# A change to a kernel

A Trainium2 kernel in raw Bass. Each change is traced through the code before it is run; then its result is given, and at the end why.

## The inputs

From the reference program:

~~~python
D_MODEL = 1024
BATCH = 1
SEQ = 512
DEPTH = 1
MIX_WIDTH = D_MODEL
NSA_WIDTH = MIX_WIDTH // 2
NSA_HEAD_DIM = 64
NSA_HEADS = NSA_WIDTH // NSA_HEAD_DIM
NSA_KV_HEADS = 2
NSA_GROUP = NSA_HEADS // NSA_KV_HEADS
NSA_KV_WIDTH = NSA_KV_HEADS * NSA_HEAD_DIM
CMP_STRIDE = 16
CMP_BLOCK = 2 * CMP_STRIDE
CMP_HIDDEN = 4 * NSA_HEAD_DIM
SEL_BLOCK = 64
N_SELECT = 16
WINDOW = 512
Q_BLOCK = 128
FORCED_SCORE = 1.0e4
MLSTM_WIDTH = MIX_WIDTH - NSA_WIDTH
MLSTM_HEADS = 4
MLSTM_V_DIM = MLSTM_WIDTH // MLSTM_HEADS
MLSTM_QK_DIM = MLSTM_V_DIM // 2
MLSTM_QK_WIDTH = MLSTM_HEADS * MLSTM_QK_DIM
MLSTM_CHUNK = 64
CONV_WIDTH = 4
REL_BUCKETS = 32
REL_MAX_DISTANCE = 128
MEM_TOKENS = 256
XATTN_HEADS = 4
XATTN_HEAD_DIM = D_MODEL // XATTN_HEADS
D_FF = -(-8 * D_MODEL // (3 * 256)) * 256
NORM_EPS = 1e-6
NEG_INF = -1.0e30
IN_WIDTH = sum(IN_SIZES)
IN_OFFSETS = tuple(int(o) for o in np.cumsum(IN_SIZES)[:-1])
DEPTH_2 = 2
N_A = DEPTH_2 // 2
N_B = DEPTH_2 - N_A
N_HEADS = 16
def setup_inputs(seed=0):
    out = dict(first_inputs(seed))
    for name, value in second_inputs(seed + 1).items():
        if name != "x":
            out[name + "_2"] = value
    return out
def setup_inputs(seed=0):
    import zlib
    import numpy as np
    out = dict(_drawn_inputs(seed))
    spreads = {}
    factors = {'cmp_pos_k': 8.0,
     'cmp_pos_v': 6.615,
     'conv_b': 5.522,
     'mlstm_norm': 3.57,
     'mix_norm_post': 3.404,
     'xattn_norm_pre': 4.263,
     'mem_norm': 2.747,
     'xattn_norm_post': 4.194,
     'ffn_norm_pre': 3.757,
     'ffn_norm_post': 5.925,
     'ffn1_norm_2': 8.0,
     'mix_norm_2': 8.0,
     'ffn2_norm_2': 8.0,
     'conv_b_pw1_2': 59.51,
     'conv_b_dw_2': 53.205,
     'conv_ln_g_2': 45.592,
     'conv_ln_b_2': 64.0,
     'conv_b_pw2_2': 61.584,
     'kv_norm_2': 26.468,
     'final_norm_2': 8.698}
    for name, (base, spread) in spreads.items():
        noise = np.random.default_rng([zlib.crc32(name.encode()), seed]).standard_normal(out[name].shape)
        drawn = base * np.exp(spread * noise) if base else spread * noise
        out[name] = __import__('jax').numpy.asarray(drawn.astype(out[name].dtype))
    for name, factor in factors.items():
        out[name] = (out[name] * factor).astype(out[name].dtype)
    return out
~~~

## The kernel

This version passes the check below. Parts that the changes do not touch are left out, as marked.

~~~python
import concourse.bass as bass
import numpy as np
from concourse import mybir
from contextlib import ExitStack
P = 128
D, S, MEM, DFF = 1024, 512, 256, 2816
HALF = 256
KC = D // P
FC = DFF // P
TB = S // P
DH = 64
NCMP = S // 16 - 1
GW = 2 * NCMP + 2
TAPS = 31
PAD = TAPS - 1
PIECES = [(c, 0, S) for c in range(KC - 1)] + [(KC - 1, h * S // 2, S // 2) for h in range(2)]
SHARES = [(7, 11, 13)] * (KC - 2) + [(10, 8, 13)] + [(13, 6, 12), (13, 8, 10)]
# ... lines 18 to 36 left out
ML_ROW = 2 * S + 2 * P
# ... lines 38 to 50 left out
UNIT = KC * P
RING = 4
# ... lines 53 to 55 left out
CONV_UNITS = {"gu0": 12, "gu1": 12, "dn1": KC, "gu2": 8, "dn2": KC, "gu3": 0, "dn3": KC, "gu4": 8}
PAIRS = [(n, (2 * FC - c) // 2 if n[0] == "g" else KC // 2) for n, c in CONV_UNITS.items()]
SLABS = ("dn1", "dn2", "dn3")
TAIL = {"dn1": "dt1", "dn2": "dt2", "dn3": "dt3"}
LEAD_CHUNKS, TAIL_AT = 8, 16
TAIL_CHUNKS = FC - TAIL_AT
# ... lines 62 to 66 left out
BLOCK = 4 * P
# ... lines 68 to 74 left out
STAGES = [("in", 32, 24), ("out", 8, 8), ("xkv", 16, 16), ("xq", 8, 8), ("xo", 8, 8),
          ("gu0", 44, 12), ("dn0", 24, 8), ("gu1", 44, 12), ("dn1", 16, 16), ("dt1", 8, 8), ("pw1", 16, 16),
          ("pw2", 8, 8), ("gu2", 44, 8), ("dn2", 16, 16), ("dt2", 8, 8), ("kv", 16, 16), ("gu3", 44, 0),
          ("dn3", 16, 16), ("dt3", 8, 8), ("q", 8, 8), ("o", 8, 8), ("gu4", 44, 8), ("dn4", 24, 8)]
OPERANDS = [("mix", 8), ("cmp", 2), ("nsa", 4), ("ml", 4), ("mem", 8), ("xq", 8), ("xo", 8),
            ("gu0", 16), ("gu1", 16), ("pw1", 8), ("pw2", 2 * len(LN_GROUPS)), ("gu2", 8), ("kv", 8),
            ("q", 8), ("o", 8), ("gu4", 8)]
WHOLE = {"post_x": 4, "post_ffn": 7}
NORMS = [("mix", 8, 7, 1), ("mem", 8, 9, 1), ("post_mix", 8, 9, 1), ("xq", 8, 0, 1), ("post_x", 12, 13, 2), ("gu0", 0, 0, 1),
         ("post_ffn", 9, 10, 2), ("gu1", 0, 0, 1), ("pw1", 8, 9, 1), ("ln_0", 0, 0, 2), ("ln_1", 0, 0, 2), ("gu2", 8, 9, 1),
         ("kv", 8, 9, 1), ("q", 8, 9, 1), ("gu4", 8, 9, 1), ("final", 9, 8, 2)]
# ... lines 86 to 88 left out
GU_BANKS = {"gu0": ((1, 2, 3, 4), (0, 5, 6, 7), (4, 5, 6, 7)), "gu1": ((0, 1, 2, 3), (4, 5, 6, 7), (4, 5, 6, 7)),
            "gu2": ((0, 1, 2, 3), (4, 5, 6, 7)), "gu4": ((0, 1, 2, 3), (4, 5, 6, 7))}
# ... lines 91 to 98 left out
def starts(sizes):
    found, at = {}, 0
    for name, size, *_ in sizes:
        found[name], at = at, at + size
    return found, at
U0, UNITS = starts(STAGES)
B0, _ = starts([(n, b) for n, _, b in STAGES])
UEND = {n: U0[n] + k for n, k, _ in STAGES}
BEND = {n: B0[n] + b for n, _, b in STAGES}
R0, _ = starts(OPERANDS)
SQ0, _ = starts([(n, sq) for n, sq, _, _ in NORMS])
# ... lines 110 to 115 stand in the diff
PARTED0, _ = starts([(f, LEAD_CHUNKS + TAIL_CHUNKS if f"dn{f}" in SLABS else FC) for f in range(5)])
SPLIT0, _ = starts([(n, NPAIRS[n] // 2 - 1 if n in NPAIRS else 0) for n, _, _ in STAGES])
NORM, _ = starts([(n, stats) for n, _, _, stats in NORMS])
# ... lines 119 to 128 left out
        self.eng, self.sem, self.base, self.n = eng, sem, 0, 0
# ... lines 130 to 142 left out
def block_program(nc, t, out):
    f32, f32r = mybir.dt.float32, mybir.dt.float32r
    ALU, ACT, AX = mybir.AluOpType, mybir.ActivationFunctionType, mybir.AxisListType
    mult, add, sub, amax, amin = ALU.mult, ALU.add, ALU.subtract, ALU.max, ALU.min
    ctx = ExitStack()
    with ctx:
        def held(stack):
            return lambda name, width, dt=f32: stack.enter_context(nc.sbuf_tensor(name, [P, width], dt))
        sb = held(ctx)
        def sem(name):
            return ctx.enter_context(nc.semaphore(name))
        def dram(name, shape):
            return nc.dram_tensor(name, shape, f32).ap()
        with ExitStack() as h:
            w_raw, s_raw = held(h)("w_raw", RING * UNIT), held(h)("s_raw", RING * UNIT)
# ... lines 158 to 181 left out
        with ExitStack() as ph:
# ... lines 183 to 186 left out
            qk, mo, gsb = p("qk", 4 * S), p("mo", 4 * S), p("gsb", S)
            gate, kc = p("gate", TB * 24), p("k_cmp", NCMP + 1)
            ml_col = p("ml_col", 2 * 4 * TB)
            cmp_h, cmp_w2, gbias = p("cmp_h", 4 * GW), p("cmp_w2", 4 * DH), p("gbias", 2)
            with ExitStack() as q:
# ... lines 192 to 199 left out
                onehot, r_bias = qk[:, 0:S + 8], mo[:, 0:HBM_BIAS]
# ... lines 201 to 204 left out
            with ExitStack() as q:
                p2 = held(q)
                decay, weight_sum = p2("decay", 4 * ML_ROW), p2("weight_sum", 4 * S)
# ... lines 208 to 232 left out
        stab_dram = dram("ml_stabilizer", (4, S))
# ... lines 234 to 251 left out
        conv_in, gates_in, gates_turned = (sem(n) for n in ("conv_in", "gates_in", "gates_turned"))
        gathered, hid_bias, hid_act, cmp_proj, cmp_out = (sem(n) for n in ("gathered", "hid_bias", "hid_act", "cmp_proj", "cmp_out"))
# ... lines 254 to 261 stand in the diff
        c_half, c_half_out = sem("c_half"), sem("c_half_out")
        c_glu, c_diag, c_pe, c_taps, c_product_made, c_product_used, c_conv, c_cent, c_norm, c_acc_made, c_sq, c_sums = (
            sem("c_" + n) for n in ("glu", "diag", "pe", "taps", "product_made", "product_used", "conv", "cent", "norm", "acc_made",
# ... lines 265 to 269 left out
        mix_r_made, mix_spread, xq_summed = sem("mix_r_made"), sem("mix_spread"), sem("xq_summed")
        s_v, s_vout, s_qk, s_kept, s_taken, s_scan, s_wt, s_turned, s_wT_made, s_pv, s_const = (
            sem("st_" + n) for n in ("v", "vout", "qk", "kept", "taken", "scan", "wt", "turned", "wT_made", "pv", "const"))
# ... lines 273 to 280 stand in the diff
            at = (s % 4) * 2 * S + half * S
            return n_p[:, at:at + n]
        def nsa_col(kind, s, half):
# ... lines 284 to 288 left out
        def stick_pair(tile, slot, n, row=S, at=0):
            return tile[:, slot * 2 * row:(slot + 1) * 2 * row].rearrange("p (h n) -> p h n", n=row)[:, :, at:at + n]
        def cut(tile, k, w=S):
            return tile[:, bass.ds(k * w, w)]
        def col(name, c=0):
            return vec[:, bass.ds(c + VEC[name], 1)]
# ... lines 295 to 298 left out
        ml_rows = [sq[0:4, 0:S], g_raw[0:4, 0:S], sq[0:4, S:2 * S], acc[0:4, :], t0[0:4, :], t1[0:4, :]]
        stab, stab_masked = ml_space[:, 12 * S:16 * S], ml_space[:, 4 * S:8 * S]
        def ml_decay(i, half):
            pair, kb = ML_ITEMS[i]
            at = (2 * pair + half) * ML_ROW + ML_AT[kb]
            return decay[:, at:at + S - kb * P]
        def ml_both(i):
            pair, kb = ML_ITEMS[i]
            both_rows = decay[:, 2 * pair * ML_ROW:(2 * pair + 2) * ML_ROW].rearrange("p (h n) -> p h n", n=ML_ROW)
# ... lines 308 to 355 left out
        def block_of(tile, s, b, n=1):
            at = 2 * s * UNIT + b * BLOCK
            return tile[:, at:at + n * BLOCK]
# ... lines 359 to 419 left out
        def _(sp):
            def load_x(i):
                sp.dma_start(cut(x, i, 2 * S), t["x"][:, 2 * i:2 * i + 2].rearrange("p c n -> p (c n)")).then_inc(x_in[i], 16)
            load_x(0)
            sp.dma_start(vec[:], t["vectors"]).then_inc(vec_in, 16)
            def load(slot, src, q):
                u = 4 * q + slot
                if not (isinstance(q, int) and u < RING):
                    sp.wait_ge(w_lo_made, u - 3)
                width = src.shape[-1]
                sp.dma_start(w_raw[:, slot * UNIT:slot * UNIT + width], src).then_inc(raw_in[slot], 16)
            def flat(w):
                return w.rearrange("u p k n -> u p (k n)")
            def stage(name, w):
                w = flat(w)
                q0 = U0[name] // RING
                for it in rounds(sp, w.shape[0] // RING):
                    for j in range(RING):
                        load(j, w[bass.ds(RING * it + j, 1)].rearrange("u p n -> (u p) n"), q0 + it)
            def stage_pairs(name, w):
                w = flat(w)
                n0 = CONV_UNITS[name]
                def block(u):
                    return w[bass.ds(u, 1)].rearrange("u p n -> (u p) n")
                for u in range(n0 + 4):
                    load(u % RING, block(u), (U0[name] + u) // RING)
                def load_pairs(it):
                    for s in range(2):
                        g, u = PAIR0[name] + 2 * it + s, n0 + 4 * it + 2 * s
                        gate, up = block(u), block(u + 1)
                        sp.wait_ge(w_lo_made, U0[name] + u - 2)
# ... lines 451 to 456 stand in the diff
                        sp.dma_start(block_of(w_raw, s, 2), up[:, 0:BLOCK]).then_inc(raw_in[2 * s + 1], 16)
                for it in range(1, NPAIRS[name] // 2):
                    load_pairs(it)
            def stage_down(name, w, pairs):
                w = flat(w)
                q0 = U0[name] // RING
                g_end = PAIR0[pairs] + NPAIRS[pairs]
                for it in rounds(sp, KC // 4, peel=1):
                    for j in range(12):
                        if isinstance(it, int) and it == 0 and j < RING:
                            sp.wait_ge(pair_used, 6 * (g_end - 2 + j // 2) + 4 + j % 2)
                        k0, kn = DN_KS[j % 3]
                        src = w[bass.ds(4 * it + j // 3, 1), :, k0 * P:(k0 + kn) * P].rearrange("u p n -> (u p) n")
                        load(j % RING, src, q0 + 3 * it + j // RING)
            def stage_slabs(name, w, pairs):
# ... lines 472 to 474 left out
                def behind(pairs, j):
                    sp.wait_ge(pair_used, 6 * (PAIR0[pairs] + NPAIRS[pairs] - 2 + j // 2) + 4 + j % 2)
# ... lines 477 to 480 left out
                for p in (2, 3):
                    s, g, u = p % 2, PAIR0[name] + p, KC + 2 * p
                    first, second = part(2 * p, 1), part(2 * p + 1, 1)
                    sp.wait_ge(w_lo_made, U0[name] + u - 2)
                    sp.dma_start(block_of(w_raw, s, 3), second[:, BLOCK:2 * BLOCK]).then_inc(raw_in[2 * s + 1], 16)
                    sp.wait_ge(pair_used, 6 * (g - 2) + 1)
                    sp.dma_start(block_of(w_raw, s, 0), first[:, 0:BLOCK]).then_inc(raw_in[2 * s], 16)
                    sp.wait_ge(pair_used, 6 * (g - 2) + 4)
                    sp.dma_start(block_of(w_raw, s, 1), first[:, BLOCK:2 * BLOCK]).then_inc(raw_in[2 * s], 16)
                    sp.wait_ge(pair_used, 6 * (g - 2) + 5)
                    sp.dma_start(block_of(w_raw, s, 2), second[:, 0:BLOCK]).then_inc(raw_in[2 * s + 1], 16)
# ... lines 492 to 496 left out
            for r, (kind, n) in enumerate(IN_ORDER):
# ... lines 498 to 504 left out
                if r == 2:
                    sp.dma_start(cst[:], t["consts"]).then_inc(cst_in, 16)
# ... lines 507 to 510 left out
            stage_pairs("gu0", t["w_gu0"])
            stage_down("dn0", t["w_dn0"], "gu0")
# ... lines 513 to 523 left out
            def fetch(p):
                sp.wait_ge(spilled[p % 2], 16 * (8 + p // 2 + 1))
                if p >= 2:
                    sp.wait_ge(s_qk, 4 * (p - 1))
                    sp.wait_ge(s_v, p - 1)
# ... lines 529 to 538 left out
        def _(pe):
# ... lines 540 to 599 left out
            def gu_row(name):
                pe.wait_ge(gu_diag, 1 + ("gu0", "gu1").index(name))
# ... lines 602 to 690 left out
            def strassen(name, f):
                n0, n = CONV_UNITS[name], NPAIRS[name]
                for it in range(n // 2):
                    for s in range(2):
# ... lines 695 to 724 left out
                        product(s, "S3", "T3", "Z", False, False).then_inc(pair_used, 1)
                        pe.wait_ge(pair_lo, 4 * g + 4)
                        moved("B22")
                        product(s, "S4", "B22", "Y", False, True).then_inc(pair_used, 1)
            def pairs_left(name, f):
                return lambda: last_product(name, f, NPAIRS[name] - 1, 1)
            def slab_last(name, p, s):
# ... lines 732 to 735 left out
                product(s, "A22", "T4", "Z", False, True, True).then_inc(w_used, 2)
            def slab_pairs(name):
                for p in range(NPAIRS[name]):
# ... lines 739 to 745 left out
                    product(s, "A11", "B11", "X", True, False, True).then_inc(pair_used, 1)
# ... lines 747 to 750 left out
                    product(s, "S1", "T1", "W", True, True, True).then_inc(pair_used, 1)
# ... lines 752 to 755 left out
                    product(s, "S2", "T2", "Y", False, False, True).then_inc(pair_used, 1)
                    moved("B21")
                    product(s, "A12", "B21", "X", False, True, True).then_inc(pair_used, 1)
# ... lines 759 to 761 left out
                    product(s, "S3", "T3", "Z", False, False, True).then_inc(pair_used, 1)
                    pe.wait_ge(pair_lo, 4 * g + 4)
                    moved("B22")
                    product(s, "S4", "B22", "Y", False, True, True).then_inc(pair_used, 1)
# ... lines 766 to 826 left out
            def in_values(idx):
# ... lines 828 to 834 left out
                if idx == 4:
                    pe.wait_ge(m_colout, 1)
# ... lines 837 to 877 left out
                    nc.tensor.matmul(bank[2 * (s % 2) + half][:, 0:nsa_n(s)], qT[rs, c * S + qb * P:c * S + (qb + 1) * P],
                                     (kS, kW)[br - 1][rs, 0:nsa_n(s)], start=True, stop=True).then_inc(n_qk, 1)
            w2 = lambda w, f: cmp_w2[:, (2 * w + f) * DH:(2 * w + f + 1) * DH]
# ... lines 881 to 887 stand in the diff
                                                skip_group_check=True)
                last.then_inc(cmp_proj, 1)
            def cmp_values():
# ... lines 891 to 903 left out
            def gate_columns():
                pe.wait_ge(m_row, 1)
                for r, row in enumerate((ml_rows[0], ml_rows[3])):
                    for k in range(TB):
                        at = 3 * P + 4 * (TB * r + k)
                        last = nc.tensor.transpose(bank[7][:, at:at + 4], row[:, k * P:(k + 1) * P], ident[0:4, 0:4])
                last.then_inc(m_col, 1)
# ... lines 911 to 929 left out
            pe.wait_ge(pad_done, 1)
# ... lines 931 to 995 left out
            def nsa_values(s):
# ... lines 997 to 999 left out
                if s == 0:
                    pe.wait_ge(m_colout, 1)
# ... lines 1002 to 1017 left out
            def ml_scores(i):
                pair, kb = ML_ITEMS[i]
                if i >= 2:
                    pe.wait_ge(m_weight, i - 1)
# ... lines 1022 to 1029 left out
                last.then_inc(m_qk, 1)
            def ml_values(i):
                pair, kb = ML_ITEMS[i]
                pe.wait_ge(m_weight, i + 1)
# ... lines 1034 to 1042 left out
                last.then_inc(m_pv, 1)
# ... lines 1044 to 1244 left out
            def ln_sums(i):
                m = LN_ORDER[i]
                _, at, n = PIECES[m]
# ... lines 1248 to 1444 left out
        def _(act):
# ... lines 1446 to 1646 left out
            def post_tile(norm, src, dst, gain, c, half=None):
# ... lines 1648 to 1650 left out
                nc.scalar.activation(dst[:, c * S + at:c * S + at + n], src[:, 0:n], ACT.Copy,
                                     scale=col(gain, c)).then_inc(yb_late if half else evacuated, 1)
# ... lines 1653 to 1656 left out
            def operand_pair(post, base, gain, half, p):
                act.wait_ge(posted, base + 4 * half + p + 1)
                for c in (2 * p, 2 * p + 1):
                    nc.scalar.activation(half_of(h_hi, c, half), half_of(x, c, half), ACT.Copy, scale=col(gain, c)).then_inc(op_hi, 1)
# ... lines 1661 to 1664 left out
            def mix_high(c):
                act.wait_ge(x_in[c // 2], 16)
                nc.scalar.activation(cut(h_hi, c), cut(x, c), ACT.Copy, scale=col("mix_norm_pre", c)).then_inc(op_hi, 1)
# ... lines 1668 to 1671 left out
            act.wait_ge(bias_fill, 1)
# ... lines 1673 to 1701 left out
            for r, (kind, n) in enumerate(IN_ORDER):
# ... lines 1703 to 1712 left out
                if kind == "block" and 14 <= n < 18:
                    act.wait_ge(conv_in, n - 13)
                    nc.scalar.activation(cut(qk, n - 14), cut(qk, n - 14), ACT.Silu, bias=col("conv_b", n - 14)).then_inc(acted_mix, 1)
# ... lines 1716 to 1720 left out
                if (kind, n) == ("block", 20):
                    act.wait_ge(k_add, 4)
                    nc.scalar.activation(cmp_p, cmp_p, ACT.Exp).then_inc(k_exp, 1)
                    act.wait_ge(m_abs, 2)
                    steps.done(nc.scalar.activation(ml_rows[4], ml_rows[4], ACT.Exp, scale=-1.0))
                    nc.scalar.activation(ml_rows[4], ml_rows[4], ACT.Ln, bias=const("one", 4)).then_inc(m_soft, 1)
# ... lines 1727 to 1731 left out
                    nc.scalar.activation(pT_cmp[:], banks[1][:, S:3 * S], ACT.Copy).then_inc(n_pT, 1)
                    hidden(1)
            def ml_decays(i):
# ... lines 1735 to 1741 stand in the diff
                    dst, a = ml_decay(i, half), ml_col[:, 4 * kb + hd:4 * kb + hd + 1]
                    at = hd * S + kb * P
                    last = nc.scalar.activation(dst[:, 0:P], stab_masked[:, at:at + P], ACT.Exp, bias=a)
                    if kb < 3:
                        last = nc.scalar.activation(dst[:, P:S - kb * P], stab[:, at + P:(hd + 1) * S], ACT.Exp, bias=a)
                last.then_inc(m_decay, 1)
# ... lines 1748 to 1782 left out
            nc.scalar.activation(floor_2[:], ml_col[:, 4 * TB:8 * TB], ACT.Exp, scale=2.0).then_inc(m_floor, 1)
            for pair in range(2):
                act.wait_ge(m_pv, 4 * pair + 4)
# ... lines 1786 to 1801 left out
            for u in range(16):
# ... lines 1803 to 1806 left out
                if u - 1 in MIX_POSTS:
# ... lines 1808 to 1814 left out
                    nc.scalar.activation(cut(h_hi, c), cut(x, c), ACT.Copy, scale=col("xattn_norm_pre", c)).then_inc(op_hi, 1)
# ... lines 1816 to 1858 left out
            def second_half(name, post, base, gain):
# ... lines 1860 to 1864 left out
                act.wait_ge(gu_r_made, 1 + ("gu0", "gu1").index(name))
# ... lines 1866 to 1870 left out
                act.wait_ge(gu_spread, 1 + ("gu0", "gu1").index(name))
# ... lines 1872 to 1899 left out
            def products(m, i0, i1):
                c, _, width = PIECES[m]
# ... lines 1902 to 2075 left out
            for half in range(2):
# ... lines 2077 to 2080 left out
                for p in range(4):
                    act.wait_ge(last_out, KC * half + 2 * p + 2)
                    act.dma_start(pair_of(out, p, half), pair_of(x, p, half)).then_inc(out_done, 16)
            act.wait_ge(out_done, 16 * KC)
        @block.vector
        def _(dve):
# ... lines 2087 to 2095 left out
            def lo_part(operand, c, gain, src=x, hi=h_hi, lo=h_lo, n=S):
# ... lines 2097 to 2100 left out
                else:
                    V.scalar_tensor_tensor(cut(lo, c, n), cut(src, c, n), col(gain, c), hi_c, mult, sub).then_inc(op_lo, 1)
# ... lines 2103 to 2126 left out
                        dve.wait_ge(w_used, U0[name] + per * it + j + 1)
                        result(it, j)
            def raw(s, name_w, n=1):
# ... lines 2130 to 2135 stand in the diff
                    if name_w == "S1":
                        for slot in (2 * s, 2 * s + 1):
# ... lines 2138 to 2149 stand in the diff
                        V.tensor_tensor(raw(s, "S4"), raw(s, "A12"), raw(s, "S2"), add).then_inc(pair_sum, 1)
            def low_a(name, p, s):
                dve.wait_ge(pair_sum, 4 * (PAIR0[name] + p) + 4)
                dve.wait_ge(pair_hi, 3 * (PAIR0[name] + p) + 1)
                V.tensor_tensor(block_of(w_below, s, 0, 2), raw(s, "A11", 2), block_of(w_hi, s, 0, 2).bitcast(f32), sub).then_inc(pair_lo, 1)
            def low_s12(name, p, s):
                dve.wait_ge(pair_hi, 3 * (PAIR0[name] + p) + 2)
                V.tensor_tensor(block_of(w_lo, s, 0, 2), raw(s, "S1", 2), extra_of(s, 0, 2).bitcast(f32), sub).then_inc(pair_lo, 1)
            def low_a22(name, p, s):
                if p >= 2:
                    dve.wait_ge(w_used, U0[name] + CONV_UNITS[name] + 2 * p - 2)
                dve.wait_ge(pair_hi, 3 * (PAIR0[name] + p) + 3)
                V.tensor_tensor(pair_low(s, "A22"), raw(s, "A22"), pair_high(s, "A22").bitcast(f32), sub).then_inc(w_lo_made, 2)
            def low_s3(name, p, s):
                V.tensor_tensor(pair_low(s, "S3"), raw(s, "A21"), pair_high(s, "S3").bitcast(f32), sub).then_inc(pair_lo, 1)
            def low_s4(name, p, s):
                dve.wait_ge(w_hi_made, U0[name] + CONV_UNITS[name] + 2 * p + 2)
                V.tensor_tensor(pair_low(s, "S4"), raw(s, "S4"), pair_high(s, "S4").bitcast(f32), sub).then_inc(pair_lo, 1)
            def top(name, p, s):
                dve.wait_ge(pair_used, 6 * (PAIR0[name] + p) + 6)
                dve.wait_ge(seeded, 3 * (PAIR0[name] + p) + 2)
                V.tensor_tensor(pair_bank(s, "Y"), pair_bank(s, "Y"), cut(sq, s, HALF), add).then_inc(top_made, 1)
                V.tensor_tensor(pair_bank(s, "W"), pair_bank(s, "Z"), cut(sq, s, HALF), add).then_inc(top_made, 1)
            def gate_up(name, f, norm, gain, down, posted_first=False):
                n0, n = CONV_UNITS[name], NPAIRS[name]
# ... lines 2175 to 2187 left out
                def normed(*cs):
                    for c in cs:
# ... lines 2190 to 2192 left out
                        V.scalar_tensor_tensor(to, both(cut(x, c)), col(gain, c), both(rB[:]), mult, mult).then_inc(t_raw, 1)
# ... lines 2194 to 2215 left out
                def a_part(*cs):
                    for c in cs:
# ... lines 2218 to 2220 left out
                        elif c >= LOW_CHUNKS:
                            dve.wait_ge(pair_used, 6 * (PAIR0[name] + n))
# ... lines 2223 to 2293 left out
            def slabs(name, f, operand, gain):
                tail, n = TAIL[name], NPAIRS[name]
                def lead_out(c):
                    dve.wait_ge(w_used, U0[name] + c + 1)
                    V.scalar_tensor_tensor(cut(x, c), bank[c][:], 0.5, cut(x, c), mult, add).then_inc(evacuated, 1)
# ... lines 2299 to 2366 left out
                for c in range(KC):
# ... lines 2368 to 2371 left out
                    V.scalar_tensor_tensor(cut(x, c), bank[c % 4][:], 0.5, cut(x, c), mult, add).then_inc(evacuated, 1)
                    lo_part(operand, c, gain)
            def down(name, operand, gain, by=0.5):
                def result(it, j):
                    if j % 3 == 2:
                        c = 4 * it + j // 3
                        V.scalar_tensor_tensor(cut(x, c), bank[j // 3][:], by, cut(x, c), mult, add).then_inc(evacuated, 1)
# ... lines 2379 to 2383 left out
            def post_chunk(c, yb, gain):
                dst = (t0, t1)[c % 2]
                steps.done(V.scalar_tensor_tensor(dst[:], cut(yb, c), col(gain, c), rB[:], mult, mult))
                V.tensor_tensor(cut(x, c), cut(x, c), dst[:], add).then_inc(posted, 1)
# ... lines 2388 to 2390 left out
            def post_pair(norm, yb, made, half, p):
# ... lines 2392 to 2397 left out
                V.tensor_tensor(pair_of(x, p, half), pair_of(x, p, half), dst, add).then_inc(posted, 1)
# ... lines 2399 to 2403 left out
            def add_squares(norm, half, p):
# ... lines 2405 to 2408 left out
                else:
                    dve.wait_ge(x_summed, i)
                    V.tensor_tensor(cut(sq_x, half), cut(sq_x, half), cut(sq, 1), add).then_inc(x_summed, 1)
            def post_halves(norm, yb, made, name, gain, splits):
# ... lines 2413 to 2437 left out
                dve.wait_ge(gu_r_copied, 1 + ("gu0", "gu1").index(name))
# ... lines 2439 to 2444 left out
            def mix_add(c):
# ... lines 2446 to 2448 left out
                V.tensor_tensor(acc[:], cut(sq, 0) if c == 1 else acc[:], cut(sq, c % 2), add).then_inc(summed, 1)
            V.memset(r_bias[:, 0:P], NEG).then_inc(bias_fill, 1)
            V.memset(u_pad[:], 0.0).then_inc(pad_done, 1)
            V.memset(g_raw[:], 0.0).then_inc(pad_done, 1)
# ... lines 2453 to 2470 left out
            def gates_by_token():
                dve.wait_ge(gates_turned, 1)
                V.tensor_copy(gate[:], bank[7][:, 2 * P:2 * P + TB * 24]).then_inc(gates_part, 1)
                dve.wait_ge(gates_part, 1)
                g0 = gate[:, 0:24].rearrange("p (h r) -> p h r", r=3)[:, :, 0]
                V.tensor_scalar(g0, g0, const("has_block"), None, mult)
            def hidden_bias(w):
                dve.wait_ge(hid_turned, w + 1)
# ... lines 2479 to 2485 stand in the diff
                steps.done(V.tensor_scalar(row(0), row(0), bi, None, add))
                steps.done(V.tensor_scalar(row(1), row(1), bf, None, add))
                V.scalar_tensor_tensor(row(4), row(1), -1.0, row(1), mult, amax).then_inc(m_abs, 1)
                V.memset(row(5), 0.0).then_inc(m_abs, 1)
            def gate_rows_2():
                dve.wait_ge(m_soft, 1)
                dve.wait_ge(m_abs, 2)
                steps.done(V.scalar_tensor_tensor(row(1), row(1), 0.0, row(4), amin, sub))
                steps.done(V.tensor_tensor_scan(row(2), row(1), row(5), 0.0, add, amin))
                steps.done(V.tensor_copy(row(1), row(2)))
                steps.done(V.tensor_tensor(row(0), row(0), row(1), sub))
                steps.done(V.tensor_tensor_scan(row(2), row(0), row(0), 0.0, amax, amax))
                steps.done(V.scalar_tensor_tensor(row(3), row(1), -1.0, row(2), mult, sub))
                V.tensor_scalar(row(2), row(2), -1.0, None, mult).then_inc(m_row, 1)
# ... lines 2500 to 2503 left out
            def cmp_values_in():
                V.tensor_reduce(of_group[:], ident.rearrange("p (c j) -> p c j", j=32), AX.X, add).then_inc(k_group, 1)
# ... lines 2506 to 2519 left out
            def cmp_add():
# ... lines 2521 to 2523 left out
                for half in range(2):
# ... lines 2525 to 2527 left out
                    for qb in range(TB):
                        n = 8 * qb + 7
                        last = V.tensor_tensor(dst[:, qb, :, 0:n], scores[:, qb, :, 0:n], bias[:, :, 0:97 + P * qb:16][:, :, ::-1], add)
# ... lines 2531 to 2535 left out
            def cmp_scale():
                dve.wait_ge(k_exp, 1)
                steps.done(V.tensor_reduce(total, blocks, AX.X, add))
# ... lines 2539 to 2550 left out
            def nsa_add(s):
                c, qb, br = NSA_ITEMS[s]
                n = nsa_n(s)
                for half in range(2):
# ... lines 2555 to 2558 left out
                    V.tensor_tensor_reduce(nsa_p(s, half, n), bank[2 * (s % 2) + half][:, 0:n], toep[:, h * S:h * S + n][:, ::-1], -1.0, 3.0e38,
                                           add, amin, nsa_col(0, s, half)).then_inc(n_add, 1)
# ... lines 2561 to 2572 left out
            dve.wait_ge(pad_done, 2)
            V.tensor_tensor(cmp_fold[:], const("ident", P, 0, GW), const("ident", P, GW, P), add).then_inc(fold_made, 1)
            i = 0
            for r, (kind, n) in enumerate(IN_ORDER):
# ... lines 2577 to 2594 left out
                elif n < 6:
# ... lines 2596 to 2601 left out
                    for par in range(2):
                        for head in range(2):
                            s4 = t0[head * DH:(head + 1) * DH, :].rearrange("p (ch m e) -> p e m ch", e=2, m=8)[:, par]
                            for late in range(2):
                                V.tensor_copy(g[par * DH:(par + 1) * DH, 8 * late:8 * late + 8, head * NCMP:(head + 1) * NCMP],
                                              s4[:, :, late:late + NCMP]).then_inc(gather_part, 1)
                    V.tensor_copy(g[:, :, 2 * NCMP:2 * NCMP + 1],
                                  vec[:, VEC["pos_k"] + 16 * w:VEC["pos_k"] + 16 * w + 16].unsqueeze(2)).then_inc(gather_part, 1)
                    dve.wait_ge(gather_part, 9 * (w + 1))
# ... lines 2611 to 2817 left out
            def taps(m, n0, n1):
                c = PIECES[m][0]
                p, q, _ = SHARES[m]
# ... lines 2821 to 2851 left out
            for it in range(KC // 2):
                for j in range(4):
# ... lines 2854 to 2882 left out
                    if j % 2:
                        c = 2 * it + j // 2
                        dve.wait_ge(acted, ACTED0["pw1"] + c + 1)
                        V.scalar_tensor_tensor(conv_tap(c, PAD), t1[:], col("b_pw1", c), t0[:], add, mult).then_inc(c_glu, 1)
# ... lines 2887 to 2954 left out
            def result(name, operand, gain, bias, ready=0, places=None):
                def after(it, j):
                    c = 4 * it + j
                    b = places[it][j] if places else j
                    V.scalar_tensor_tensor(cut(x, c), bank[b][:], 0.0 if bias is None else col(bias, c), cut(x, c), add, add).then_inc(evacuated, 1)
# ... lines 2960 to 2974 left out
            gate_up("gu3", 3, None, "ffn1_1", "dn3")
# ... lines 2976 to 3013 left out
            result("o", "gu4", "ffn2_1", None, 4, O_BANKS)
            gate_up("gu4", 4, "gu4", "ffn2_1", "dn4")
            down("dn4", "final", None)
            split("dn4", 1, 12, 11)
            for half in range(2):
# ... lines 3019 to 3022 left out
                V.scalar_tensor_tensor(half_of(x, KC - 1, half), bank[3 + half][:, 0:HALF], 0.5, half_of(x, KC - 1, half), mult,
                                       add).then_inc(evacuated, 1)
                half_factor("final", half)
                dve.wait_ge(half_spread, 5 + half)
                for c in range(KC):
                    V.scalar_tensor_tensor(half_of(x, c, half), half_of(x, c, half), col("final_norm", c), bank[(7, 0)[half]][:, 0:HALF],
                                           mult, mult).then_inc(last_out, 1)
        @block.gpsimd
# ... lines 3031 to 3038 stand in the diff
                    pool.wait_ge(stat_done, NORM[name])
                G.memset(acc[:, 0:n], 0.0).then_inc(summed, 1)
                for c in range(chunks):
                    pool.wait_ge(squared, SQ0[name] + c + 1)
                    pool.wait_ge(summed, base + c + 1)
                    G.tensor_tensor(acc[:, 0:n], acc[:, 0:n], sq[:, (c % 2) * S:(c % 2) * S + n], add).then_inc(summed, 1)
            def sum_post(name):
# ... lines 3046 to 3048 left out
                for half in (None, 0, 1):
                    for c in range(WHOLE[name]) if half is None else range(WHOLE[name], KC):
                        cols = slice(0, S) if half is None else tokens(half)
                        pool.wait_ge(squared, SQ0[name] + i + 1)
# ... lines 3053 to 3058 stand in the diff
            pool.wait_ge(bias_out, 16)
# ... lines 3060 to 3070 stand in the diff
            pool.wait_ge(m_pv, 8)
            pool.dma_start(mem[:], t["mem"].rearrange("p c n -> p (c n)")).then_inc(mem_in, 16)
# ... lines 3073 to 3079 stand in the diff
                for i in range(1, SHARES[m][1]):
                    n = PRODUCT0[m] + i
                    if i > 1:
# ... lines 3083 to 3086 left out
                    G.tensor_tensor(acc_m, cut(c_product, (n - 1) % 4)[:, 0:width] if i == 1 else acc_m, cut(c_product, n % 4)[:, 0:width],
                                    add).then_inc(c_product_used, 2 if i == 1 else 1)
# ... lines 3089 to 3091 left out
                    G.tensor_tensor(acc_m, acc_m, ln_s[:, at:at + width], sub).then_inc(c_acc_made, 1)
                if m == 3:
                    for first in range(2):
# ... lines 3095 to 3103 stand in the diff
    "mem_norm": "mem_norm", "xattn_norm_post": "xattn_norm_post", "ffn_norm_pre": "ffn_norm_pre",
    "ffn_norm_post": "ffn_norm_post", "kv_norm": "kv_norm_2", "final_norm": "final_norm_2", "b_dw": "conv_b_dw_2",
    "ln_g": "conv_ln_g_2", "ln_b": "conv_ln_b_2", "b_pw2": "conv_b_pw2_2", "conv_b": "conv_b", "mlstm_norm": "mlstm_norm",
# ... lines 3107 to 3122 left out
def constants():
# ... lines 3124 to 3135 left out
    return np.ascontiguousarray(np.concatenate([made[n] for n, _ in CONSTS], axis=1), dtype=np.float32)
# ... lines 3137 to 3189 left out
~~~

## The check

Each version is built for the chip and then run in the instruction-level simulator with its race detector on. The run must end, and the outputs must be finite and agree with the reference within bounds. A version can fail by a data race, a semaphore race, a deadlock, NaN or inf, wrong values, a read of memory that it has not written, or a refusal by the build. The simulator fills memory that was never written with NaN and refuses most reads of bytes that still belong to an earlier tile.

## Change 1, to the kernel above

~~~diff
--- before.py
+++ after.py
@@ -110,6 +110,7 @@
 ACTED0, _ = starts([("gu0", FC), ("gu1", FC), ("pw1", KC + 1), ("gu2", FC), ("gu3", FC), ("gu4", FC)])
 SUM0, _ = starts([(n, sums) for n, _, sums, _ in NORMS])
 PAIR0, _ = starts(PAIRS)
+S1_0, _ = starts([(n, k - 2 if n[0] == "g" else 0) for n, k in PAIRS])
 NPAIRS = dict(PAIRS)
 T_RAW0, _ = starts([(n, 12 if n[0] == "g" else 4) for n, _ in PAIRS])
 T_PART0, _ = starts([(n, 7) for n, _ in PAIRS])
@@ -254,8 +255,8 @@
         n_qk, n_add, n_exp, n_scaled, n_turned, n_pT, n_pv = (sem("nsa_" + n) for n in ("qk", "add", "exp", "scaled", "turned", "pT", "pv"))
         k_qk, k_clear, k_add, k_exp, k_group = (sem("cmp_" + n) for n in ("qk", "clear", "add", "exp", "group"))
         hid_turned, hid_rows, fold_made = sem("hid_turned"), sem("hid_rows"), sem("cmp_fold_made")
-        m_row, m_col, m_colout, m_stab_out, m_stab_in, m_masked, m_floor, m_qk, m_decay, m_weight, m_added, m_pv = (
-            sem("ml_" + n) for n in ("row", "col", "colout", "stab_out", "stab_in", "masked", "floor", "qk", "decay", "weight", "added", "pv"))
+        m_row, m_col, m_colout, m_stab_moved, s1_base, m_masked, m_floor, m_qk, m_decay, m_weight, m_added, m_pv = (
+            sem("ml_" + n) for n in ("row", "col", "colout", "stab_moved", "s1_base", "masked", "floor", "qk", "decay", "weight", "added", "pv"))
         m_h, m_sq, m_ms, m_var, m_root = (sem("ml_" + n) for n in ("h", "sq", "ms", "var", "root"))
         m_soft, m_inv, m_factor = sem("ml_soft"), sem("ml_inv"), sem("ml_factor")
         x_qk, x_max, x_exp, x_scaled, x_turned, x_pT, x_pv = (sem("x_" + n) for n in ("qk", "max", "exp", "scaled", "turned", "pT", "pv"))
@@ -273,8 +274,8 @@
         pair_hi, pair_lo, pair_sum, pair_used = (sem("pair_" + n) for n in ("hi", "lo", "sum", "used"))
         seeded, top_made = sem("pair_seeded"), sem("pair_top_made")
         t_raw, t_hi, t_lo = sem("t_raw"), sem("t_hi"), sem("t_lo")
-        last_out, out_done, w2_in = sem("last_out"), sem("out_done"), sem("w2_in")
-        gb_in, bias_fill, pad_done, gather_part, gates_part, m_abs = (sem(n) for n in ("gb_in", "bias_fill", "pad_done", "gather_part", "gates_part", "ml_abs"))
+        last_out, out_done, cmp_in = sem("last_out"), sem("out_done"), sem("cmp_in")
+        s1_in, bias_fill, pad_done, gather_part, gates_part, m_abs = (sem(n) for n in ("s1_in", "bias_fill", "pad_done", "gather_part", "gates_part", "ml_abs"))
         def nsa_n(s):
             return P * (NSA_ITEMS[s][1] + 1)
         def nsa_p(s, half, n):
@@ -451,6 +452,8 @@
                         sp.dma_start(block_of(w_raw, s, 3), up[:, BLOCK:2 * BLOCK]).then_inc(raw_in[2 * s + 1], 16)
                         sp.wait_ge(pair_used, 6 * (g - 2) + 1)
                         sp.dma_start(block_of(w_raw, s, 0), gate[:, 0:BLOCK]).then_inc(raw_in[2 * s], 16)
+                        sp.wait_ge(pair_used, 6 * (g - 2) + 2)
+                        sp.dma_start(block_of(s_raw, s, 0), up[:, 0:BLOCK]).then_inc(s1_base, 16)
                         sp.wait_ge(pair_used, 6 * (g - 2) + 4)
                         sp.dma_start(block_of(w_raw, s, 1), gate[:, BLOCK:2 * BLOCK]).then_inc(raw_in[2 * s], 16)
                         sp.wait_ge(pair_used, 6 * (g - 2) + 5)
@@ -881,7 +884,7 @@
             def cmp_keys():
                 hid = lambda f, h: cmp_h[:, f * GW + h * NCMP:f * GW + (h + 1) * NCMP]
                 pe.wait_ge(hid_act, 2)
-                pe.wait_ge(w2_in, 16)
+                pe.wait_ge(cmp_in, 32)
                 for h in range(2):
                     for f in range(2):
                         last = nc.tensor.matmul(bank[7][h * DH:(h + 1) * DH, 0:NCMP], w2(0, f), hid(f, h), start=f == 0, stop=f == 1,
@@ -1735,7 +1738,7 @@
                 pair, kb = ML_ITEMS[i]
                 if i == 0:
                     act.wait_ge(m_colout, 1)
-                    act.wait_ge(m_stab_in, 16)
+                    act.wait_ge(m_stab_moved, 32)
                     act.wait_ge(m_masked, 4 * TB)
                 for half in range(2):
                     hd = 2 * pair + half
@@ -2130,6 +2133,8 @@
                 if name_w in ("S1", "S2", "S4"):
                     return block_of(s_raw, s, ("S1", "S2", "S4").index(name_w), n)
                 return block_of(w_raw, s, ("A11", "A12", "A21", "A22").index(name_w), n)
+            def by_dma(name, p):
+                return name[0] == "g" and p >= 2
             def sums(name, p, s, turn, *names):
                 g = PAIR0[name] + p
                 for name_w in names:
@@ -2138,12 +2143,16 @@
                             dve.wait_ge(raw_in[slot], 16 * ((U0[name] + CONV_UNITS[name]) // RING + SPLIT0[name] + 2 * turn + 1))
                         if p == 0:
                             dve.wait_ge(w_used, U0[name] + CONV_UNITS[name] - 2)
-                        V.tensor_tensor(raw(s, "S1"), raw(s, "A21"), raw(s, "A22"), add).then_inc(pair_sum, 1)
+                        if by_dma(name, p):
+                            dve.wait_ge(s1_in, 16 * (S1_0[name] + p - 1))
+                        else:
+                            V.tensor_tensor(raw(s, "S1"), raw(s, "A21"), raw(s, "A22"), add).then_inc(pair_sum, 1)
                     elif name_w == "S3":
-                        dve.wait_ge(pair_sum, 4 * g + 1)
-                        V.tensor_tensor(raw(s, "A21"), raw(s, "A11"), raw(s, "A21"), add).then_inc(pair_sum, 1)
+                        if not by_dma(name, p):
+                            dve.wait_ge(pair_sum, 4 * g + 1)
+                        V.tensor_tensor(raw(s, "A21"), raw(s, "A11"), raw(s, "A21"), add).then_inc(pair_sum, 2 if by_dma(name, p) else 1)
                     elif name_w == "S2":
-                        dve.wait_ge(pair_sum, 4 * g + 1)
+                        dve.wait_ge(pair_sum, 4 * g + (2 if by_dma(name, p) else 1))
                         V.tensor_tensor(raw(s, "S2"), raw(s, "S1"), raw(s, "A11"), add).then_inc(pair_sum, 1)
                     else:
                         dve.wait_ge(pair_sum, 4 * g + 3)
@@ -2479,7 +2488,7 @@
                 V.tensor_copy(cmp_h[:, 2 * w * GW:(2 * w + 2) * GW], bank[4][:, 2 * w * GW:(2 * w + 2) * GW]).then_inc(hid_bias, 2)
             row = lambda k: ml_rows[k]
             def gate_rows_1():
-                dve.wait_ge(gb_in, 16)
+                dve.wait_ge(cmp_in, 32)
                 bi, bf = gbias[0:4, 0:1], gbias[0:4, 1:2]
                 steps.done(V.tensor_copy(row(0), gsb[MI:MI + 4, :]))
                 steps.done(V.tensor_copy(row(1), gsb[MF:MF + 4, :]))
@@ -3031,8 +3040,8 @@
         def _(pool):
             G = nc.gpsimd
             pool.dma_start(onehot[0:32, 0:S + 8], t["onehot_rel"]).then_inc(rel_in, 16)
-            pool.dma_start(cmp_w2[:], t["cmp_w2"]).then_inc(w2_in, 16)
-            pool.dma_start(gbias[0:4, :], t["gate_bias"]).then_inc(gb_in, 16)
+            pool.dma_start(cmp_w2[:], t["cmp_w2"]).then_inc(cmp_in, 16)
+            pool.dma_start(gbias[0:4, :], t["gate_bias"]).then_inc(cmp_in, 16)
             def sum_chunks(name, n=S, chunks=KC):
                 base = SUM0[name]
                 if NORM[name]:
@@ -3053,6 +3062,12 @@
                         pool.wait_ge(summed, SUM0[name] + i + 1)
                         G.tensor_tensor(acc[:, cols], acc[:, cols], sq[:, 0:cols.stop - cols.start], add).then_inc(summed, 1)
                         i += 1
+            def first_sums(name, w):
+                w = w.rearrange("u p k n -> u p (k n)")
+                for p in range(2, NPAIRS[name]):
+                    up = w[CONV_UNITS[name] + 2 * p + 1]
+                    pool.wait_ge(s1_base, 16 * (S1_0[name] + p - 1))
+                    pool.dma_start(block_of(s_raw, p % 2, 0), up[:, BLOCK:2 * BLOCK], accum_op=add).then_inc(s1_in, 16)
             pool.wait_ge(bias_sb, 1)
             pool.wait_ge(bias_fill, 1)
             pool.dma_start(bias_dram, r_bias[0:8, :]).then_inc(bias_out, 16)
@@ -3060,11 +3075,11 @@
             pool.dma_start(toep[:].rearrange("p (h n) -> p h n", n=S),
                            bass.AP(tensor=bias_dram.tensor, offset=1, ap=[[1, P], [HBM_BIAS, 8], [1, S]])).then_inc(toep_in, 16)
             pool.wait_ge(m_row, 1)
-            pool.dma_start(stab_dram, ml_rows[2]).then_inc(m_stab_out, 16)
-            pool.wait_ge(m_stab_out, 16)
+            pool.dma_start(stab_dram, ml_rows[2]).then_inc(m_stab_moved, 16)
+            pool.wait_ge(m_stab_moved, 16)
             pool.wait_ge(w_used, UEND["in"])
-            pool.dma_start(stab, bass.AP(tensor=stab_dram.tensor, offset=0, ap=[[0, P], [1, 4 * S]])).then_inc(m_stab_in, 16)
-            pool.wait_ge(m_stab_in, 16)
+            pool.dma_start(stab, bass.AP(tensor=stab_dram.tensor, offset=0, ap=[[0, P], [1, 4 * S]])).then_inc(m_stab_moved, 16)
+            pool.wait_ge(m_stab_moved, 32)
             for k in range(4 * TB):
                 pool.wait_ge(n_add, 2 * (8 + k))
                 G.tensor_tensor(stab_masked[:, k * P:(k + 1) * P], stab[:, k * P:(k + 1) * P], const("not_after"), add).then_inc(m_masked, 1)
@@ -3073,7 +3088,9 @@
             sum_chunks("mem", MEM)
             sum_chunks("post_mix")
             sum_post("post_x")
+            first_sums("gu0", t["w_gu0"])
             sum_post("post_ffn")
+            first_sums("gu1", t["w_gu1"])
             sum_chunks("pw1")
             for m, (_, at, width) in enumerate(PIECES):
                 acc_m = cut(c_acc, m % 2)[:, 0:width]
@@ -3095,9 +3112,12 @@
                         pool.wait_ge(ln_first, 1)
                         G.tensor_tensor(cut(cv, first), cut(cv, first), ln_s[:], sub).then_inc(c_cent, 1)
             sum_chunks("gu2")
+            first_sums("gu2", t["w_gu2"])
             sum_chunks("kv")
+            first_sums("gu3", t["w_gu3"])
             sum_chunks("q")
             sum_chunks("gu4")
+            first_sums("gu4", t["w_gu4"])
             sum_chunks("final", chunks=KC - 1)
 _VECTORS = {
     "mix_norm_pre": "mix_norm_pre", "mix_norm_post": "mix_norm_post", "xattn_norm_pre": "xattn_norm_pre",
~~~

### Trace

1. The hunks, in order.
 - `S1_0`: new offset table, k-2 per "g" entry of `PAIRS`, 0 for slabs.
 - Semaphores: `m_stab_out` and `m_stab_in` become `m_stab_moved`; `w2_in` and `gb_in` become `cmp_in`; `s1_base` and `s1_in` are new.
 - `load_pairs`: an SP DMA of `up[:, 0:BLOCK]` into `s_raw` block 0 of side s, +16 on `s1_base`.
 - `cmp_keys` and `gate_rows_1` wait `cmp_in` 32; `ml_decays` waits `m_stab_moved` 32.
 - `sums`: for "g" stages with p >= 2, S1 becomes a wait on `s1_in`; S3 adds 2 to `pair_sum`; S2 waits 4g+2.
 - Pool: the two small loads share `cmp_in`; `first_sums` issues accumulating DMAs; the stabilizer pair shares one semaphore; five calls of `first_sums` are placed.

2. `cmp_in`. Pool issues `cmp_w2` and `gbias`, each +16. Both consumers wait for 32, the entire total, so no wait can be met by a mixture that leaves either load unfinished. Closed.

3. `m_stab_moved`. The first DMA brings 16; `pool.wait_ge(m_stab_moved, 16)` stands before the second is issued, so the two are never in flight together. The ScalarE wait and Pool's own wait are 32. Closed.

4. Arithmetic of `S1_0`. With D_FF = 2816, FC = 22. gu0 and gu1 have (44-12)/2 = 16 pairs, so 14 DMA sums each; gu2 and gu4 have 18, so 16; gu3 has 22, so 20. `load_pairs` runs it = 1 to NPAIRS/2-1, which is p = 2 to n-1: the same count as `range(2, NPAIRS[name])`. For gu0, p = 2 waits 16, p = 3 waits 32, the last p = 15 waits 14*16 = 224. For gu1, `S1_0` = 14 and p = 2 waits 240. Producers and waiters agree in count.

5. Values. `raw` maps A21 to w_raw block 2, loaded from `up[:, 0:BLOCK]`, and A22 to block 3, loaded from `up[:, BLOCK:2*BLOCK]`. The base is A21 and the accumulated part is A22, so S1 = A21 + A22. In Pool the unit is `CONV_UNITS[name] + 2*p + 1`; in SP it is u+1 with u = n0 + 4*it + 2*s = n0 + 2p. They match. A BLOCK is 512 columns, a unit is 1024; both ends are f32. An accumulating DMA must be issued from GpSimd, as the Trainium skill's DMA page states, and it is. Legal.

6. Does the base overwrite S1 of pair g-2 too early? It waits `pair_used` 6*(g-2)+2, the completion of the product on S1 and T1. The low part of S1 is made by `low_s12` and feeds that product. S2 sits in block 1, and S4 reads A12 and S2, not block 0. S2 itself read S1 before `low_s12` took both blocks. PE's own waits before that product are left out, but the order of use agrees. No overwrite is shown.

7. `pair_sum`. Per pair the original gives 4: S1, S3, S2, S4. With DMA, S3 gives 2, then S2 and S4 one each: still 4. S4 waits 4g+3 and `low_a` 4g+4, both reachable. S2's wait for 4g+2 needs S3 issued earlier on VectorE; the calls that name the order are left out, so this stays open. S3 dropping its wait on S1 is sound in the DMA case, since VectorE's S1 no longer reads A21 and the DMAs read DRAM.

8. Can Pool hold up the pairs? gu0 comes after `sum_post("post_x")` and before `sum_post("post_ffn")`, which serves results of dn0; gu1 follows that sum; gu3 follows the "kv" sum, and `STAGES` has kv before gu3, and "q" after dn3. The placements follow stage order. No cycle appears in the printed lines.

9. `s1_base` with two DMAs. Is the base of p = 2 sure to have landed before the base of p = 3 is issued? Take gu0, pairs 0 to 3. SP for p = 2 waits `pair_used` at pair 0's second product, issues the base into side 0, then waits for pair 0's fourth and fifth. For p = 3 it waits `w_lo_made` at U0+n0+6-2 = U0+n0+4, which is pair 1's A22, then pair 1's first and second products, and issues the base into side 1. All these are progress of pairs 0 and 1. Pairs 0 and 1 form S1 on VectorE and need nothing from `s1_base`. No SP wait names `s1_base`.

10. Pool's wait for p = 2 is `s1_base` >= 16. The Trainium skill's DMA page says each of the up to 16 engines posts its own +1, that completion is not FIFO per issuing queue, and that two DMAs in flight on one semaphore can fill each other's count; it calls for one semaphore per in-flight slot. So 15 increments of p = 2 and one of p = 3 can meet 16 while part of side 0's base is missing. The A22 accumulate could then add to old bytes, and the late base would overwrite it.

11. Could a hidden order close this? It would have to make pair 1's second product or its A22 low part wait on pair 2's S1. Pair 2's S1 waits for `raw_in` of all its blocks, one issued only after pair 0's fifth product; pair 1 is the next pair on PE. The VectorE interleaving is left out, but nothing printed puts pair 2's S1 before pair 1's low parts. Not closed.

12. `s1_in` has the same shape. Pool issues the accumulate of p = 2, waits `s1_base` 32, and issues that of p = 3 without waiting for `s1_in`. VectorE's wait for p = 2 is 16, which the increments of both can meet. The next pairs repeat it: the base of p = 4 is behind pair 2's product, which needs `s1_in` 16, not 32, so p = 3 and p = 4 also share the count. By contrast `raw_in[slot]` is separate per slot and S1 waits for both DMAs of its turn.

13. Weighing. The renamed semaphores, counts, values and stage order hold. The first fault met is in gu0 at Pool's first wait on `s1_base`: one semaphore carries two DMAs on alternating sides, with an intermediate threshold and no order between them; `s1_in` follows. The detector should report a wait that different increments can meet. The data race on `s_raw` is its consequence and ranks second; the unseen order of S3 and S2 is the lesser risk. The forecast is a semaphore race, the doubt being whether the detector regards DMAs of one queue as ordered.

Verdict before the run: it fails with a semaphore race (chance of passing: 24 in 100).

### Result

The version failed with a semaphore race.

~~~text
SemaphoreRace: SP (I-361) increments semaphore 174:ml_s1_base from 16 to 32 and is not ordered after Pool (I-36216)'s wait for it >= 16, which can be met by SP (I-351) (incremented it to 16) and also by this update: on hardware the wait may pass after either.
~~~

## Trying a fix

Step 10 found it: SP I-351 is gu0's base for p = 2, I-361 the base for p = 3, and Pool's I-36216 the wait for 16 on `s1_base`. Step 12's `s1_in` has the same slip; each transfer must land before the next.

~~~diff
--- before.py
+++ after.py
@@ -456,4 +456,5 @@
                         sp.dma_start(block_of(s_raw, s, 0), up[:, 0:BLOCK]).then_inc(s1_base, 16)
                         sp.wait_ge(pair_used, 6 * (g - 2) + 4)
+                        sp.wait_ge(s1_base, 16 * (S1_0[name] + 2 * it + s - 1))
                         sp.dma_start(block_of(w_raw, s, 1), gate[:, BLOCK:2 * BLOCK]).then_inc(raw_in[2 * s], 16)
                         sp.wait_ge(pair_used, 6 * (g - 2) + 5)
@@ -3069,4 +3070,5 @@
                     pool.wait_ge(s1_base, 16 * (S1_0[name] + p - 1))
                     pool.dma_start(block_of(s_raw, p % 2, 0), up[:, BLOCK:2 * BLOCK], accum_op=add).then_inc(s1_in, 16)
+                    pool.wait_ge(s1_in, 16 * (S1_0[name] + p - 1))
             pool.wait_ge(bias_sb, 1)
             pool.wait_ge(bias_fill, 1)
~~~

SP and Pool each wait for the full count of their own transfer before the next, so each later increment follows the increments a consumer counted. With p = 2 * it + s, the thresholds match the consumers', across stages too. An issued DMA needs neither new wait, so no cycle arises, and no semaphore is added. The unseen order of S3 before S2, and left-out waits on `pair_sum`, remain the main risk. Chance of passing: 77 in 100.

The patched version passed the check.

The pass confirms that ordering each transfer after the previous one's full count removes the race, and that the added waits close no cycle in the simulator; the patched version was not run on a chip. It cures the fault. It gives up overlap between successive bases and between successive accumulates, and SP's load of block 1 now also waits for the base. The `s1_in` hunk was not tested alone.

## Why change 1 failed

For DMA increments like these, a wait for at least a count holds only if a further increment is ordered after the wait or after the increments that it counted. Before the change VectorE formed every S1 itself, with no DMA in the sum.

On a chip (not run) the accumulate could add to old bytes, and a late base could overwrite its result, so the harm is real.

The trace in hindsight. Steps 9 to 11 decided it and hold. Steps 6, 7 and 11, and in step 12 the account of p = 4, rested partly on left-out PE waits and call order. The failing run names `s1_base` alone and does not report the `s1_in` of step 12. The pass of the patched version settles, in the simulator, the open order of S3 and S2 and the doubt about deadlock. The failing run settles the doubt in step 13: issue from one queue did not order the second base's increment after those of the first.

To carry over. When a change puts successive DMAs on one semaphore with rising thresholds, check that each DMA is issued only after something proves that the previous DMA has completed or that the wait on its threshold has passed; the compute-progress waits on earlier pairs here did not.
